# A change to a kernel

A Trainium2 kernel in Tile. Each change is traced through the code before it is run; then its result is given, and at the end why.

## The inputs

From the reference program:

~~~python
D_MODEL = 1024
BATCH = 1
SEQ = 256
DEPTH = 2
HEAD_DIM = 64
A_WIDTH = D_MODEL // 2
A_HEADS = A_WIDTH // HEAD_DIM
B_WIDTH = D_MODEL - A_WIDTH
DECAY_RANK = 64
ICL_RANK = 64
GATE_RANK = 128
CONV_WIDTH = 31
GN_EPS = 64e-5
A_PROJ = 3 * A_WIDTH + DECAY_RANK + ICL_RANK + GATE_RANK
EVEN_IN = A_PROJ + 2 * B_WIDTH
C_HEADS = D_MODEL // (2 * HEAD_DIM)
ODD_IN = 3 * D_MODEL
Q_BLOCK = 128
ROPE_THETA = 10000.0
ATTN_SCALE = HEAD_DIM ** -0.5
D_FF = 2816
N_EVEN = (DEPTH + 1) // 2
N_ODD = DEPTH // 2
kernel_name = "hybrid_rwkv7_conformer_diffattn_macaron"
_drawn_inputs = setup_inputs
def setup_inputs(seed: int = 0) -> dict:
    key = jax.random.key(seed)
    ks = iter(jax.random.split(key, 40))
    f32 = jnp.float32
    def nrm(shape, scale):
        return jax.random.normal(next(ks), shape, f32) * scale
    def gain(shape):
        return 1.0 + nrm(shape, 0.02)
    return {
        "x": nrm((BATCH, SEQ, D_MODEL), 1.0),
        "ffn_norm": gain((DEPTH, 2, D_MODEL)),
        "ffn_w_gate": nrm((DEPTH, 2, D_MODEL, D_FF), D_MODEL ** -0.5),
        "ffn_w_up": nrm((DEPTH, 2, D_MODEL, D_FF), D_MODEL ** -0.5),
        "ffn_w_down": nrm((DEPTH, 2, D_FF, D_MODEL), D_FF ** -0.5),
        "mix_norm": gain((DEPTH, D_MODEL)),
        "a_w_in": nrm((N_EVEN, D_MODEL, EVEN_IN), D_MODEL ** -0.5),
        "a_mu": jax.random.uniform(next(ks), (N_EVEN, A_PROJ), f32, 0.0, 1.0),
        "a_w0": jax.random.uniform(next(ks), (N_EVEN, A_WIDTH), f32, -3.0, 1.0),
        "a_w2": nrm((N_EVEN, DECAY_RANK, A_WIDTH), DECAY_RANK ** -0.5),
        "a_a0": nrm((N_EVEN, A_WIDTH), 0.1),
        "a_a2": nrm((N_EVEN, ICL_RANK, A_WIDTH), ICL_RANK ** -0.5),
        "a_g2": nrm((N_EVEN, GATE_RANK, A_WIDTH), GATE_RANK ** -0.5),
        "a_k_k": 0.85 + nrm((N_EVEN, A_WIDTH), 0.05),
        "a_k_a": 1.0 + nrm((N_EVEN, A_WIDTH), 0.05),
        "a_r_k": nrm((N_EVEN, A_HEADS, HEAD_DIM), 0.1),
        "a_ln_w": gain((N_EVEN, A_WIDTH)),
        "a_ln_b": nrm((N_EVEN, A_WIDTH), 0.02),
        "b_glu_bias": nrm((N_EVEN, 2 * B_WIDTH), 0.02),
        "b_dw": nrm((N_EVEN, CONV_WIDTH, B_WIDTH), CONV_WIDTH ** -0.5),
        "b_dw_bias": nrm((N_EVEN, B_WIDTH), 0.02),
        "b_ln_w": gain((N_EVEN, B_WIDTH)),
        "b_ln_b": nrm((N_EVEN, B_WIDTH), 0.02),
        "e_w_out": nrm((N_EVEN, D_MODEL, D_MODEL), D_MODEL ** -0.5),
        "c_w_in": nrm((N_ODD, D_MODEL, ODD_IN), D_MODEL ** -0.5),
        "c_q_norm": gain((N_ODD, HEAD_DIM)),
        "c_k_norm": gain((N_ODD, HEAD_DIM)),
        "c_lq1": nrm((N_ODD, HEAD_DIM), 0.1),
        "c_lk1": nrm((N_ODD, HEAD_DIM), 0.1),
        "c_lq2": nrm((N_ODD, HEAD_DIM), 0.1),
        "c_lk2": nrm((N_ODD, HEAD_DIM), 0.1),
        "c_sub_norm": gain((N_ODD, 2 * HEAD_DIM)),
        "c_w_out": nrm((N_ODD, D_MODEL, D_MODEL), D_MODEL ** -0.5),
    }
def setup_inputs(seed=0):
    import zlib
    import numpy as np
    out = dict(_drawn_inputs(seed))
    spreads = {}
    factors = {'ffn_norm': 2.993,
     'a_a0': 2.996,
     'a_k_k': 8.0,
     'a_ln_w': 6.765,
     'a_ln_b': 5.001,
     'b_glu_bias': 4.594,
     'b_ln_w': 4.812,
     'b_ln_b': 4.585,
     'c_q_norm': 6.006,
     'c_k_norm': 6.487,
     'c_lk2': 8.0,
     'c_sub_norm': 5.953}
    for name, (base, spread) in spreads.items():
        noise = np.random.default_rng([zlib.crc32(name.encode()), seed]).standard_normal(out[name].shape)
        drawn = base * np.exp(spread * noise) if base else spread * noise
        out[name] = __import__('jax').numpy.asarray(drawn.astype(out[name].dtype))
    for name, factor in factors.items():
        out[name] = (out[name] * factor).astype(out[name].dtype)
    return out
~~~

## The kernel

This version passes the check below. Parts that the changes do not touch are left out, as marked.

~~~python
import math
from contextlib import ExitStack
import numpy as np
import concourse.bass as bass
import concourse.tile as tile
from concourse import mybir
from concourse._compat import with_exitstack
from concourse.masks import make_identity
F32 = mybir.dt.float32
F32R = mybir.dt.float32r
BF16 = mybir.dt.bfloat16
AF = mybir.ActivationFunctionType
ALU = mybir.AluOpType
AX = mybir.AxisListType
P = 128
D = 1024
T = 256
DT = D // P
FF = 2816
NF = FF // P
HALF = NF // 2
AW = 512
HD = 64
NH = 8
CW = 31
KAPPA = math.exp(-0.5)
LAM_INIT = 0.8 - 0.6 * math.exp(-0.3 * 1)
_PCOLS = {}
# ... lines 29 to 36 left out
NPRM = _n
_MCOLS = {}
# ... lines 39 to 43 left out
NMSK = _n
def _masks():
    m = np.zeros((P, NMSK), np.float32)
    def put(name, a):
        o, w = _MCOLS[name]
        m[:a.shape[0], o:o + w] = a.reshape(a.shape[0], w)
    def level(s):
        i = np.arange(32)[:, None]
        j = np.arange(32)[None, :]
        m = (i // (2 * s) == j // (2 * s)) & (i % (2 * s) < s) & (j % (2 * s) >= s)
        return np.tile(m.astype(np.float32), (4, 1))
# ... lines 55 to 57 left out
    put("m_1", level(1))
    put("m_i", np.tile(np.eye(32, dtype=np.float32), (4, 1)))
    put("m_e", np.tile(np.eye(HD, dtype=np.float32), (2, 1)))
    put("m_l", np.concatenate([level(s) for s in (2, 4, 8, 16)], axis=1))
    ch = np.arange(P)[:, None, None] // HD + 2 * np.arange(4)[None, :, None]
    sel = (ch == np.arange(NH)[None, None, :]).astype(np.float32)
    put("sel", sel)
    put("selT", sel.transpose(2, 1, 0))
    c = np.arange(P) // HD
    put("blk", (c[:, None] == c[None, :]).astype(np.float32))
    return m
A_ORDER = (6, 2, 3, 0, 1, 7, 9, 8, 10, 4, 5)
LEVEL_FILL = ((1, 1), (2, 0), (3, 1), (1, 1))
PE_TAP = 16
GM_FILL, CH_FILL = 1, 0
WIDE = 9
@with_exitstack
def trunk(ctx: ExitStack, tc: tile.TileContext, x_in, gu_w, dn_w, ain_w, aout_w, cin_w, cout_w,
          lora_w, g2_w, prm_in, msk_in, qk_gain, rope, out, stop=None):
    nc = tc.nc
    V, S, G, TE = nc.vector, nc.scalar, nc.gpsimd, nc.tensor
    const = ctx.enter_context(tc.tile_pool(name="const", bufs=1))
    act = ctx.enter_context(tc.tile_pool(name="act", bufs=1))
    wp = ctx.enter_context(tc.tile_pool(name="wp", bufs=1))
    tmp = ctx.enter_context(tc.tile_pool(name="tmp", bufs=1))
    psp = ctx.enter_context(tc.tile_pool(name="psp", bufs=1, space=bass.MemoryType.PSUM))
    xT = act.tile([P, DT, T], F32, name="xT")
    prm = const.tile([P, NPRM], F32, name="prm")
    nc.sync.dma_start(out=prm, in_=prm_in)
    nc.sync.dma_start(out=xT[:, 0:4, :], in_=x_in[:, 0:4, :])
    lora = const.tile([P, AW], F32, name="lora")
    g2 = const.tile([P, AW], F32, name="g2")
    def pc(name, i):
        o, w = _PCOLS[name]
        return prm[:, o + i:o + i + 1]
    ident = const.tile([P, P], F32, name="ident")
    make_identity(nc, ident)
    ones = const.tile([P, P], F32, name="ones")
    G.memset(ones, 1.0)
    msk = const.tile([P, NMSK], F32, name="msk")
    def late_loads():
        nc.sync.dma_start(out=lora, in_=lora_w)
        nc.sync.dma_start(out=g2, in_=g2_w)
        nc.sync.dma_start(out=msk, in_=msk_in)
    def mk(name):
        o, w = _MCOLS[name]
        return msk[:, o:o + w]
# ... lines 105 to 110 left out
    def mm_ps(name, shape=(P, 512)):
        t = psp.tile([P, 512], F32, tag="mm", bufs=4, name=name)
        return t
    specs = []
    def add_gu(i):
        for f in range(NF):
            specs.append((gu_w[i, f], 2048))
    def add_dn(i):
        for d in range(DT):
            for h in range(2):
                specs.append((dn_w[i, d, h], HALF * P))
# ... lines 122 to 138 left out
    raws, his, los = {}, {}, {}
    RAW_AHEAD, SPLIT_AHEAD = 3, 1
    SPLIT = 1024
    class Parts:
        def __init__(self, parts, m):
            self.parts, self.m = parts, m
        def __getitem__(self, key):
            sl = key[1]
            i = sl.start // self.m
            return self.parts[i][:, sl.start - i * self.m:sl.stop - i * self.m]
    def emit_dma(i):
        src, n = specs[i]
        r = wp.tile([P, 2048], F32, tag="raw", bufs=3, name=f"raw{i}")
        if i == 0:
            nc.sync.dma_start(out=r[:, :512], in_=src[:, :512])
            nc.sync.dma_start(out=xT[:, 4:8, :], in_=x_in[:, 4:8, :])
            nc.sync.dma_start(out=r[:, 512:1024], in_=src[:, 512:1024])
            nc.sync.dma_start(out=r[:, 1024:], in_=src[:, 1024:])
        else:
            nc.sync.dma_start(out=r[:, :n], in_=src)
        raws[i] = r
    def shared(i):
        return 38 <= i < 53 or 129 <= i < 145
    def emit_split(i):
        n = specs[i][1]
# ... lines 164 to 166 left out
        for a in range(0, n, m):
            b = min(a + m, n)
            h = wp.tile([P, SPLIT], F32R, tag="hi", bufs=4, name=f"hi{i}_{a}")
            l = wp.tile([P, SPLIT], F32R, tag="lo", bufs=4, name=f"lo{i}_{a}")
# ... lines 171 to 180 left out
    def next_w():
        i = st["use"]
        st["use"] += 1
        while st["dma"] < min(len(specs), i + RAW_AHEAD + 1):
            emit_dma(st["dma"])
            st["dma"] += 1
# ... lines 187 to 193 left out
    xh = act.tile([P, DT, T], F32R, name="xh")
    xl = act.tile([P, DT, T], F32R, name="xl")
    ssq = act.tile([P, T], F32, name="ssq")
    def stage_x(d, gain):
        S.activation(xh[:, d, :], xT[:, d, :], AF.Copy, scale=gain)
        V.scalar_tensor_tensor(xl[:, d, :], xT[:, d, :], gain, xh[:, d, :].bitcast(F32),
                               op0=ALU.mult, op1=ALU.subtract)
    def add_sq(d):
        sq = tmp.tile([P, T], F32, tag="sq", bufs=2, name="sq")
        if d == 0:
            S.activation(ssq, xT[:, d, :], AF.Square)
        else:
            S.activation(sq, xT[:, d, :], AF.Square)
            V.tensor_tensor(ssq, ssq, sq, op=ALU.add)
    def cvec(name, val):
        t = const.tile([P, 1], F32, name=name)
        G.memset(t, val)
        return t
    eps6, eps5, epsg = cvec("eps6", 1e-6), cvec("eps5", 1e-5), cvec("epsg", 64e-5)
    def ln_exp_table():
        tc.keep_in_program_order(S.preload_act_table_set("natural_log_exp_and_others"))
    def norm_b():
        ps = mm_ps("ps_nrm")
        TE.matmul(ps[:, :T], lhsT=ones, rhs=ssq, start=True, stop=True)
        r = tmp.tile([P, T], F32, tag="rstd", bufs=1, name="rstd")
        rsqrt(r, ps[:, :T], 1.0 / D, eps6, 1e-6)
        return r
    def rsqrt(dst, src, scale, eps, eps_val):
        shape = [dst.shape[0], dst.free_size()]
        if shape[1] > 16:
            m = tmp.tile([P, T], F32, tag="rm", bufs=1, name="rm")[:shape[0], :shape[1]]
            t = tmp.tile([P, T], F32, tag="rt", bufs=1, name="rt")[:shape[0], :shape[1]]
        else:
            m = tmp.tile([P, 16], F32, tag="rms", bufs=2, name="rms")[:shape[0], :shape[1]]
            t = tmp.tile([P, 16], F32, tag="rts", bufs=2, name="rts")[:shape[0], :shape[1]]
        S.activation(dst, src, AF.Ln, bias=eps[:shape[0]], scale=scale)
        V.tensor_scalar(m, src, -0.5 * scale, -0.5 * eps_val, op0=ALU.mult, op1=ALU.add)
        S.activation(dst, dst, AF.Exp, scale=-0.5)
        V.tensor_tensor(t, dst, dst, op=ALU.mult)
        V.tensor_tensor(t, t, m, op=ALU.mult)
        V.scalar_tensor_tensor(dst, t, 1.5, dst, op0=ALU.add, op1=ALU.mult)
    def mm3(ps, wh, wl, ah, al, k, first, last):
        TE.matmul(ps, lhsT=wh, rhs=ah, start=first, stop=False)
        TE.matmul(ps, lhsT=wh, rhs=al, start=False, stop=False)
        TE.matmul(ps, lhsT=wl, rhs=ah, start=False, stop=last)
    def ffn(i, next_gain, final=False, first=False):
        with tc.tile_pool(name="hp", bufs=1) as hp:
            ffn_body(hp, next_gain, final, first)
    def ffn_body(hp, next_gain, final, first):
        hh = hp.tile([P, NF, T], F32R, name="hh")
        hl = hp.tile([P, NF, T], F32R, name="hl")
        for f in range(NF):
# ... lines 246 to 259 left out
            gu = tmp.tile([P, 2, T], F32, tag="gu", bufs=2, name="gu")
            V.tensor_tensor(gu, ps.rearrange("p (a t) -> p a t", a=2),
                            rstd.unsqueeze(1).to_broadcast([P, 2, T]), op=ALU.mult)
            sg = tmp.tile([P, T], F32, tag="silu", bufs=2, name="silu")
            S.activation(sg, gu[:, 0, :], AF.Silu)
            hf = tmp.tile([P, T], F32, tag="hf", bufs=2, name="hf")
# ... lines 266 to 270 left out
        for d in range(DT):
# ... lines 272 to 279 left out
            V.scalar_tensor_tensor(xT[:, d, :], ps[:, :T], 0.5, xT[:, d, :],
                                   op0=ALU.mult, op1=ALU.add)
            if final:
                nc.sync.dma_start(out=out[:, d, :], in_=xT[:, d, :])
# ... lines 284 to 286 left out
    def dump_x():
        nc.sync.dma_start(out=out, in_=xT)
    def out_proj(yh, yl, order, next_gain):
        ln_exp_table()
        for c in range(4):
            wh, wl = next_w()
            for j in range(2):
                d = 2 * c + j
                ps = mm_ps("ps_op")
                for n, k in enumerate(order):
                    sl = slice((j * DT + k) * P, (j * DT + k + 1) * P)
                    mm3(ps[:, :T], wh[:, sl], wl[:, sl], yh[k], yl[k], k,
                        n == 0, n == DT - 1)
                V.tensor_tensor(xT[:, d, :], ps[:, :T], xT[:, d, :], op=ALU.add)
                stage_x(d, next_gain(d))
                add_sq(d)
    def rwkv_conv(next_gain):
        with tc.tile_pool(name="rw", bufs=1) as rw, \
                tc.tile_pool(name="wps", bufs=1, space=bass.MemoryType.PSUM) as wps:
            rwkv_conv_body(rw, wps, next_gain)
    def rwkv_conv_body(rw, wps, next_gain):
        def w_ps(name):
            return wps.tile([P, 512], F32, tag="w", bufs=4, name=name)
        norm = []
        mu1 = rw.tile([P, 14], F32, name="mu1")
        o, w = _PCOLS["a_mu"]
        V.tensor_scalar(mu1, prm[:, o:o + w], -1.0, 1.0, op0=ALU.mult, op1=ALU.add)
        def wide(name, n=1024, dt=F32):
            return rw.tile([P, 1040], dt, tag="wide", bufs=WIDE, name=name)[:, :n]
        def wide2(name, dt=F32):
            return rw.tile([P, 2048], dt, tag="wide2", bufs=4, name=name)
        def strip(name, tag=None):
            return rw.tile([P, 2, NH, 32], F32, tag=tag or name, name=name)
        def tile1(name, bufs=2):
            return rw.tile([P, T], F32, tag="t1", bufs=bufs, name=name)
        def p4(t):
            return t.rearrange("p (a t) -> p a t", a=4)
        def u16(t):
            return t.rearrange("p (u t) -> p u t", u=16)
        lo2 = tmp.tile([P, 2, T], F32, tag="gu", bufs=2, name="lowrank")
        dst = {12: lo2[:, 0, :], 13: lo2[:, 1, :]}
        zs = [rw.tile([P, T + 1], F32, name=f"z{i}") for i in range(2)]
# ... lines 329 to 331 left out
        def in_parts(c, evac, order=(0, 1)):
            w, pss = [], {}
            def part(j, k0):
# ... lines 335 to 344 left out
                if k0 + 2 == DT:
                    if not norm:
                        norm.append(norm_b())
                    evac(2 * c + j, ps)
            return [lambda j=j, k=k: part(j, k) for j in order for k in range(0, DT, 2)]
        def in_pair(c, evac, order=(0, 1)):
            for f in in_parts(c, evac, order):
                f()
        filler, rest = [], []
        def fill(n, m=0):
            for queue, count in ((filler, n), (rest, m)):
                for _ in range(min(count, len(queue))):
                    queue.pop(0)()
        def evac_a(f, ps):
            z = zs[zi[0] % 2]
            zi[0] += 1
            V.tensor_tensor(z[:, 1:], ps[:, :T], norm[0], op=ALU.mult)
            S.activation(dst[f], z[:, 1:], AF.Copy, scale=mu1[:, f:f + 1])
            V.scalar_tensor_tensor(dst[f], z[:, :T], pc("a_mu", f), dst[f], op0=ALU.mult,
                                   op1=ALU.add)
        def in_wide(name, f0):
            t = wide(name)
            for i in range(4):
                dst[f0 + i] = p4(t)[:, i, :]
            return t
        in_pair(6, evac_a, (1, 0))
        sgd = rw.tile([P, T], F32, name="sgd")
        S.activation(sgd, lo2[:, 1, :], AF.Sigmoid)
        th = tmp.tile([P, T], F32, tag="hf", bufs=2, name="th")[:HD]
        S.activation(th, lo2[:HD, 0, :], AF.Tanh)
        cs, ar = wide("cs"), wide("ar")
        for out_, w, rows, rhs in ((cs, "a_w0", slice(0, HD), th), (ar, "a_a0", slice(HD, P), lo2[HD:, 0, :])):
            for h in range(2):
                ps = w_ps("ps_lr")
                for j in range(2):
                    p = 2 * h + j
                    TE.matmul(ps[:, j * T:(j + 1) * T], lhsT=lora[rows, p * P:(p + 1) * P], rhs=rhs,
                              start=True, stop=True)
                for j in range(2):
                    p = 2 * h + j
# ... lines 385 to 395 left out
        ki = tmp.tile([P, T], F32, tag="hf", bufs=2, name="ki")[:NH]
        V.tensor_scalar(ki, psn[:NH, :T], 1e-24, None, op0=ALU.max)
        S.activation(ki, ki, AF.Ln)
        S.activation(ki, ki, AF.Exp, scale=-0.5)
        ka1 = rw.tile([P, 4], F32, name="ka1")
        o, w = _PCOLS["a_k_a"]
        V.tensor_scalar(ka1, prm[:, o:o + w], -1.0, 1.0, op0=ALU.mult, op1=ALU.add)
        am = wide("am")
        for p in range(4):
# ... lines 405 to 408 left out
        G.memset(u16(scan0)[:, :, 0:1], 0.0)
        V.tensor_tensor_scan(cs, scan0, cs, 0.0, op0=ALU.mult, op1=ALU.add)
        cs3 = u16(cs)
        pt = wide("pt", 1040).rearrange("p (u t) -> p u t", u=16)
# ... lines 413 to 416 left out
        ec = rw.tile([P, 4, 3], F32, name="ec")
        V.tensor_tensor(ec, cs4[:, :, 0:3, 63], cs4[:, :, 0:3, 31], op=ALU.subtract)
        V.tensor_tensor(ec, ec, cs4[:, :, 1:4, 31], op=ALU.add)
        pi = wide("pi")
        S.activation(u16(pi), pt[:, :, 1:], AF.Exp, scale=KAPPA)
# ... lines 422 to 424 left out
        for h in range(2):
            ps = w_ps("ps_kkb")
            for j in range(2):
                TE.matmul(ps[:, j * T:(j + 1) * T], lhsT=selT[:, 2 * h + j, :], rhs=ki,
                          start=True, stop=True)
            for j in range(2):
                p = 2 * h + j
# ... lines 432 to 434 left out
        G.tensor_tensor(ar, ar, pi, op=ALU.mult)
        kb = wide2("kb").rearrange("p (u s t) -> p u s t", u=8, s=4)
        ra = wide2("ra").rearrange("p (u a t) -> p u a t", u=16, a=2)
        rat = ra.rearrange("p u a t -> p u (a t)")
        pair = lambda t: t.rearrange("p (u c t) -> p u c t", u=8, c=2)
        V.tensor_tensor(kb[:, :, 0::3, :], pair(k), pair(pi), op=ALU.mult)
        V.tensor_tensor(kb[:, :, 1:3, :], pair(kk), pair(ar), op=ALU.mult)
        pt_ = pt.rearrange("p (u c) t -> p u c t", c=2)
        ra_ = ra.rearrange("p (u c) a t -> p u c a t", c=2)
        for cp in range(2):
            V.scalar_tensor_tensor(ra_[:, :, cp, 1 - cp, :], pair(kk)[:, :, cp, :], -1.0,
                                   pt_[:, :, cp, 0:HD], op0=ALU.mult, op1=ALU.mult)
        gl = rw.tile([P, 4, CW - 1 + T], F32, tag="gl", name="gl")
        G.memset(gl[:, :, :CW - 1], 0.0)
        cv = rw.tile([P, 4, T], F32, name="cv")
        u1 = {}
        nlnw, nlnb = rw.tile([P, 4], F32, name="nlnw"), rw.tile([P, 4], F32, name="nlnb")
# ... lines 452 to 454 left out
        nbias = rw.tile([P, 4], F32, name="nbias")
        o = _PCOLS["b_glu_bias"][0] + 4
        V.tensor_scalar(nbias, prm[:, o:o + 4], -1.0, None, op0=ALU.mult)
        def ctile(name, tag="sq"):
            return tmp.tile([P, T], F32, tag=tag, bufs=2, name=name)
        def evac_b(f, ps):
            i = f - 14
            if i < 4:
                z = rw.tile([P, T], F32, tag="u1", bufs=2, name="u1")
# ... lines 464 to 466 left out
            i -= 4
            z = ctile("u2")
            V.tensor_tensor(z, ps[:, :T], norm[0], op=ALU.mult)
            S.activation(z, z, AF.Exp, bias=nbias[:, i:i + 1], scale=-1.0)
            S.activation(z, z, AF.Ln, bias=1.0)
            S.activation(z, z, AF.Exp, scale=-1.0)
            V.scalar_tensor_tensor(gl[:, i, CW - 1:], u1[i], pc("b_glu_bias", i), z, op0=ALU.add,
                                   op1=ALU.mult)
        r = in_wide("r", 0)
        in_pair(0, evac_a)
        in_pair(1, evac_a)
        for cp in range(2):
            V.tensor_tensor(ra_[:, :, cp, cp, :], pair(r)[:, :, cp, :], pt_[:, :, cp, 1:],
                            op=ALU.mult)
        rk = tmp.tile([P, 4, P], F32, tag="gu", bufs=2, name="rk")
        for p in range(4):
            S.activation(rk[:, p, :], blk, AF.Copy, scale=pc("a_r_k", p))
        G.tensor_tensor(r, r, k, op=ALU.mult)
        in_pair(7, evac_b)
        in_pair(9, evac_b)
        def q(h):
            return slice((h % 2) * HD, (h % 2 + 1) * HD)
        def hk(c):
            return slice((c % 2) * HD, (c % 2 + 1) * HD)
        def hb(c):
            return hk(c + 1)
        def ram(h, c):
            return rat[q(h), (h // 2) * 4 + c, :]
        akb = [wide2(f"akb{g}").rearrange("p (h c a t) -> p h c a t", h=NH, c=2, a=2)
               for g in range(2)]
        v = in_wide("v", 8)
        filler += in_parts(8, evac_b) + in_parts(10, evac_b)
        filler += in_parts(4, evac_a) + in_parts(5, evac_a)
        def g8(t):
            return t.rearrange("p (g h t) -> p g h t", g=2, h=NH)
        kbt = [wide(f"kbt{g}").rearrange("p (c h t) -> p c h t", c=2, h=NH) for g in range(2)]
        aa = wide2("aa").rearrange("p (g h n t) -> p g h n t", g=2, h=NH, n=2)
        av = aa[:, :, :, 0, :]
        def kb_tok(g, cp):
            ps = w_ps("ps_tok")
            for p in range(4):
                TE.transpose(ps[:, p * P:(p + 1) * P],
                             kb[:, 2 * p + g, 2 * cp:2 * cp + 2, :].rearrange("p s t -> p (s t)"), ident)
            S.copy(kbt[g][:, cp], ps.rearrange("p (h t) -> p h t", h=NH))
        def a_tok(g, cp):
            ps = w_ps("ps_tok")
            for p in range(4):
                TE.transpose(ps[:, p * P:(p + 1) * P], rat[:, 4 * p + 2 * g + cp, :], ident)
            S.copy(aa[hb(cp), g, :, 1, :], ps[hb(cp)].rearrange("p (h t) -> p h t", h=NH))
        def v_tok(g):
            fill(max(0, len(filler) - after_v[0]))
            ps = w_ps("ps_tok")
            for p in range(4):
                TE.transpose(ps[:, p * P:(p + 1) * P], p4(v)[:, p, g * P:(g + 1) * P], ident)
            for cp in range(2):
                S.copy(vg[g][hk(cp), cp], ps[hk(cp)].rearrange("p (h t) -> p h t", h=NH))
        rest += [lambda g=g, cp=cp: kb_tok(g, cp) for g in range(2) for cp in range(2)]
        rest += [lambda g=g, cp=cp: a_tok(g, cp) for g in range(2) for cp in range(2) if g + cp]
        vg = [wide(f"vg{g}").rearrange("p (c h t) -> p c h t", c=2, h=NH) for g in range(2)]
        tt = wide("tt").rearrange("p (g h t) -> p g h t", g=2, h=NH)
        gt = wide("gt")
        def av_part(g):
            ps = w_ps("ps_av")
            for h in range(NH):
                for cp in range(2):
                    TE.matmul(ps[hb(cp), h * HD:(h + 1) * HD], lhsT=akb[g][hk(cp), h, cp, 1 - cp, :],
                              rhs=vg[g][hk(cp), cp, h, :], start=True, stop=True)
            S.copy(av[:, g], ps.rearrange("p (h t) -> p h t", h=NH))
        def bon_part(h):
            ps = w_ps("ps_bon")
            for j in range(2):
                p = 2 * h + j
                TE.matmul(ps[:, j * T:(j + 1) * T], lhsT=rk[:, p, :], rhs=p4(r)[:, p, :],
                          start=True, stop=True)
            V.tensor_tensor(bon[:, h * 512:(h + 1) * 512], ps, v[:, h * 512:(h + 1) * 512],
                            op=ALU.mult)
            for p in (2 * h, 2 * h + 1):
                S.activation(p4(bon)[:, p, :], p4(bon)[:, p, :], AF.Identity, bias=pc("a_ln_b", p))
            sl = slice(h * 512, (h + 1) * 512)
            G.tensor_tensor(bon[:, sl], bon[:, sl], gt[:, sl], op=ALU.mult)
            for p in (2 * h, 2 * h + 1):
                S.activation(p4(gt)[:, p, :], p4(gt)[:, p, :], AF.Copy, scale=pc("a_ln_w", p))
        def gate_part(h):
            ps = w_ps("ps_g")
            for j in range(2):
                p = 2 * h + j
                TE.matmul(ps[:, j * T:(j + 1) * T], lhsT=g2[:, p * P:(p + 1) * P], rhs=sgd,
                          start=True, stop=True)
            sl = slice(h * 512, (h + 1) * 512)
            S.copy(gt[:, sl], ps)
        rest += [lambda: gate_part(0), lambda: gate_part(1)]
        rest += [lambda: v_tok(0), lambda: v_tok(1)]
        bon = wide("bon")
        rest += [lambda: bon_part(0), lambda: bon_part(1)]
        rest += [lambda: av_part(0), lambda: av_part(1)]
        cps = []
        def dve_taps(i, count):
            V.tensor_scalar(cv[:, i, :], gl[:, i, 0:T], pc("b_dw", i * CW), pc("b_dw_bias", i),
                            op0=ALU.mult, op1=ALU.add)
            for n in range(1, count):
                V.scalar_tensor_tensor(cv[:, i, :], gl[:, i, n:n + T], pc("b_dw", i * CW + n),
                                       cv[:, i, :], op0=ALU.mult, op1=ALU.add)
        def tap_part(n):
            if n == PE_TAP:
                cps.append(mm_ps("ps_cv"))
            dg = rw.tile([P, P], F32, tag="dg", bufs=8, name="dg")
            V.tensor_scalar(dg, ident, pc("b_dw", 3 * CW + n), None, op0=ALU.mult)
            TE.matmul(cps[0][:, :T], lhsT=dg, rhs=gl[:, 3, n:n + T], start=n == PE_TAP, stop=n == CW - 1)
            if n == CW - 1:
                dve_taps(3, PE_TAP)
                V.tensor_tensor(cv[:, 3, :], cps[0][:, :T], cv[:, 3, :], op=ALU.add)
        filler += [lambda n=n: tap_part(n) for n in range(PE_TAP, CW)]
        after_v = [CW - PE_TAP]
        with tc.manual_schedule(engines={mybir.EngineType.PE}):
            fill(8)
            for g in range(2):
                for n in range(2):
                    pss = [w_ps("ps_sc"), w_ps("ps_sc")]
                    for m in range(2):
                        for cp in range(2):
                            for hp in range(2):
                                h = 4 * n + 2 * m + hp
                                u = (h // 2) * 2 + g
                                lhs = kb[q(h), u, 2 * cp:2 * cp + 2, :]
                                TE.matmul(pss[hp][:, (2 * m + cp) * P:(2 * m + cp + 1) * P], lhsT=lhs,
                                          rhs=ram(h, 2 * g + cp), start=True, stop=True)
                    for hp in range(2):
                        V.tensor_tensor(
                            akb[g][:, 4 * n + hp:4 * n + 4:2],
                            pss[hp].rearrange("p (h c a t) -> p h c a t", h=2, c=2, a=2),
                            m_k.unsqueeze(1).to_broadcast([P, 2, 2, 2, HD]), op=ALU.mult)
            fill(6)
            def quad(i):
                return slice(32 * i, 32 * i + 32)
            ns, n_, tc_, t_ = strip("ns", "wm"), strip("n_"), strip("tc_"), strip("t_")
            wm = strip("wm")
            flat = lambda t, g: t[:, g].rearrange("p h t -> p (h t)")
            for g in range(2):
                for i in range(4):
                    S.copy(ns[quad(i), g],
                           akb[g][quad(i), :, 1 - i // 2, i // 2, 32 * (i % 2):32 * (i % 2) + 32])
                V.tensor_tensor(tc_[:, g], ns[:, g], m_1.unsqueeze(1).to_broadcast([P, NH, 32]),
                                op=ALU.mult)
                V.transpose(flat(n_, g), flat(ns, g))
                V.tensor_tensor(tc_[:, g], tc_[:, g], m_i.unsqueeze(1).to_broadcast([P, NH, 32]),
                                op=ALU.add)
                V.transpose(flat(t_, g), flat(tc_, g))
            def strips(ps, g, lhs, rhs):
                for h in range(NH):
                    for i in range(4):
                        TE.matmul(ps[quad(i), h * 32:(h + 1) * 32], lhsT=lhs[quad(i), g, h, :],
                                  rhs=rhs[quad(i), g, h, :], start=True, stop=True)
                return ps[:, :T].rearrange("p (h t) -> p h t", h=NH)
            for lv in range(4):
                for g in range(2):
                    ps = strips(w_ps("ps_w"), g, n_, tc_)
                    V.tensor_tensor(wm[:, g], ps, m_l[:, lv, :].unsqueeze(1).to_broadcast([P, NH, 32]),
                                    op=ALU.mult)
                    fill(*LEVEL_FILL[lv])
                for g in range(2):
                    ps = strips(w_ps("ps_t"), g, t_, wm)
                    V.tensor_tensor(tc_[:, g], tc_[:, g], ps, op=ALU.add)
                    V.transpose(flat(t_, g), flat(tc_, g))
                    fill(*LEVEL_FILL[lv])
            for half in range(2):
                sl = slice(64 * half + 32, 64 * half + 64)
                G.memset(tt[sl, :, :, 0:32], 0.0)
            for g in range(2):
                for i in range(4):
                    S.copy(tt[quad(i), g, :, 32 * (i % 2):32 * (i % 2) + 32], tc_[quad(i), g])
                ps = w_ps("ps_w5")
                for h in range(NH):
                    for half in range(2):
                        TE.matmul(ps[quad(2 * half + 1), h * 32:(h + 1) * 32],
                                  lhsT=akb[g][quad(2 * half), h, 1 - half, half, 32:64],
                                  rhs=t_[quad(2 * half), g, h, :], start=True, stop=True)
                for half in range(2):
                    i = quad(2 * half + 1)
                    V.tensor_copy(wm[i, g], ps[i, :T].rearrange("p (h t) -> p h t", h=NH))
                fill(3, 1)
            for g in range(2):
                ps = w_ps("ps_t5")
                for h in range(NH):
                    for half in range(2):
                        TE.matmul(ps[quad(2 * half), h * 32:(h + 1) * 32],
                                  lhsT=wm[quad(2 * half + 1), g, h, :],
                                  rhs=tc_[quad(2 * half + 1), g, h, :], start=True, stop=True)
                for half in range(2):
                    i = quad(2 * half)
                    V.tensor_copy(tt[i, g, :, 32:64], ps[i, :T].rearrange("p (h t) -> p h t", h=NH))
                fill(3, 1)
            ma = g8(wide("ma"))
            for g in range(2):
                for b in range(2):
                    ps = w_ps("ps_gm")
                    hs = slice(4 * b, 4 * b + 4)
                    for h in range(4 * b, 4 * b + 4):
                        for c in range(2 * g, 2 * g + 2):
                            n = 2 if c else 1
                            o = (h % 4) * P
                            TE.matmul(ps[hb(c), o:o + n * HD], lhsT=tt[hb(c), g, h, :],
                                      rhs=aa[hb(c), g, h, 0:n, :], start=True, stop=True)
                    pn = ps.rearrange("p (h n t) -> p h n t", h=4, n=2)
                    S.copy(vg[g][hb(0), 0, hs], pn[hb(0), :, 0, :])
                    V.tensor_copy(vg[g][hb(1), 1, hs], pn[hb(1), :, 0, :])
                    rows = slice(0, P) if g else hb(1)
                    (V.tensor_copy if b else S.copy)(ma[rows, g, hs], pn[rows, :, 1, :])
                fill(GM_FILL, 1)
            fill(0, len(rest))
            bx, by, bz, bw = w_ps("ps_x"), w_ps("ps_y"), w_ps("ps_z"), w_ps("ps_w")
            def half_ps(t, i):
                return t[:, i * T:(i + 1) * T]
            def p_a(t):
                return t.rearrange("p (a t) -> p a t", a=4)
            def kbv(c, ps):
                for h in range(NH):
                    TE.matmul(ps[q(h), (h // 2) * HD:(h // 2 + 1) * HD],
                              lhsT=kbt[c // 2][:, c % 2, h, :], rhs=vg[c // 2][:, c % 2, h, :],
                              start=h < 2 or c == 0, stop=c == 0)
            pm = rw.tile([P, 2, 4, HD], F32, tag="n_", name="pm")
            def bm(c, ps):
                for h in range(NH):
                    TE.matmul(ps[q(h), (h // 2) * HD:(h // 2 + 1) * HD],
                              lhsT=ma[hb(c), c // 2, h, :], rhs=kbt[c // 2][hb(c), c % 2, h, :],
                              start=True, stop=True)
                V.tensor_tensor(pm[:, c - 1], p_a(ps), m_e.unsqueeze(1).to_broadcast([P, 4, HD]),
                                op=ALU.add)
            def rm(c, ps):
                for h in range(NH):
                    TE.matmul(ps[q(h), (h // 2) * HD:(h // 2 + 1) * HD],
                              lhsT=ma[hb(c), c // 2, h, :],
                              rhs=akb[c // 2][hb(c), h, c % 2, c % 2, :], start=True, stop=True)
                rc = ra[:, :, c % 2].rearrange("p (a c) t -> p a c t", a=4)[:, :, c]
                V.tensor_tensor(rc, p_a(ps), rc, op=ALU.add)
            states = {}
            def step(c, ps):
                s = rw.tile([P, 4, HD], F32, tag="state", bufs=3, name="state")
                if c:
                    for h in range(NH):
                        TE.matmul(ps[q(h), (h // 2) * HD:(h // 2 + 1) * HD],
                                  lhsT=pm[q(h), c - 1, h // 2, :], rhs=states[c][q(h), h // 2, :],
                                  start=False, stop=h >= NH - 2)
                V.tensor_tensor(s, p_a(ps), ec[:, :, c:c + 1].to_broadcast([P, 4, HD]), op=ALU.mult)
                states[c + 1] = s
            def y_own(g):
                pss = [w_ps("ps_yb"), w_ps("ps_yb")]
                for h in range(NH):
                    for cp in range(2):
                        o = (h // 2) * HD
                        TE.matmul(pss[h % 2][hk(cp), o:o + HD], lhsT=akb[g][:, h, cp, cp, :],
                                  rhs=vg[g][:, cp, h, :], start=h < 2 or g + cp == 0, stop=g + cp == 0)
                return [p[:, :T] for p in pss]
            def y_state(c, pss):
                for n in range(4):
                    for hp in range(2):
                        TE.matmul(pss[hp][hk(c), n * HD:(n + 1) * HD],
                                  lhsT=ra[q(hp), 4 * n + c, c % 2, :], rhs=states[c][q(hp), n, :],
                                  start=False, stop=n == 3)
            kbv(0, half_ps(bx, 0))
            step(0, half_ps(bx, 0))
            bm(1, half_ps(bx, 1))
            bm(2, half_ps(by, 1))
            kbv(1, half_ps(by, 0))
            rm(1, half_ps(bw, 0))
            fill(CH_FILL)
            step(1, half_ps(by, 0))
            rm(2, half_ps(bz, 1))
            kbv(2, half_ps(bz, 0))
            rm(3, half_ps(bw, 1))
            fill(CH_FILL)
            step(2, half_ps(bz, 0))
            y0 = y_own(0)
            y_state(1, y0)
            y1 = y_own(1)
            y_state(2, y1)
            y_state(3, y1)
            fill(len(filler))
        def quarters(t):
            return [t[:, i * T:(i + 1) * T] for i in range(4)]
        dve_taps(0, CW)
        dve_taps(2, CW)
        i = 1
        S.activation(cv[:, i, :], gl[:, i, 0:T], AF.Identity, scale=pc("b_dw", i * CW),
                     bias=pc("b_dw_bias", i))
        for n in range(1, CW):
            tap = tile1("tap")
            S.activation(tap, gl[:, i, n:n + T], AF.Copy, scale=pc("b_dw", i * CW + n))
            G.tensor_tensor(cv[:, i, :], cv[:, i, :], tap, op=ALU.add)
        ps = mm_ps("ps_lnm")
        for i in range(4):
            TE.matmul(ps[:, :T], lhsT=ones, rhs=cv[:, i, :], start=i == 0, stop=i == 3)
        mb = ctile("lnmean", "silu")
        S.activation(mb, ps[:, :T], AF.Copy, scale=1.0 / AW)
        V.tensor_tensor(cv, cv, mb.unsqueeze(1).to_broadcast([P, 4, T]), op=ALU.subtract)
        ps = mm_ps("ps_lnv")
        for i in range(4):
            sq = ctile("lnsq")
            S.activation(sq, cv[:, i, :], AF.Square)
            TE.matmul(ps[:, :T], lhsT=ones, rhs=sq, start=i == 0, stop=i == 3)
        rl = ctile("lnr", "silu")
        rsqrt(rl, ps[:, :T], 1.0 / AW, eps5, 1e-5)
        yh2 = quarters(rw.tile([P, 4 * T], F32R, tag="gl", name="yhb"))
        yl2 = quarters(wide("ylb", dt=F32R))
        for i in range(4):
            z = cv[:, i, :]
            V.tensor_tensor(z, z, rl, op=ALU.mult)
            e = ctile("sig")
            S.activation(e, z, AF.Exp, bias=nlnb[:, i:i + 1], scale=nlnw[:, i:i + 1])
            V.tensor_scalar(z, z, pc("b_ln_w", i), pc("b_ln_b", i), op0=ALU.mult, op1=ALU.add)
            S.activation(e, e, AF.Ln, bias=1.0)
            S.activation(e, e, AF.Exp, scale=-1.0)
# ... lines 778 to 781 left out
        ya = wide("ya")
        yhl = wide2("yhl", dt=F32R)
        yah, yal = yhl[:, :4 * T], yhl[:, 4 * T:]
        yh, yl = quarters(yah), quarters(yal)
        for g in range(2):
            y = [p.rearrange("p (h t) -> p h t", h=4) for p in (y0, y1)[g]]
            yg = rw.tile([P, 4, 2, HD], F32, tag=("tc_", "t_")[g], name="yg")
            mean = rw.tile([P, 2, 4], F32, tag="gn", bufs=4, name="gmean")
            for hp in range(2):
                V.tensor_reduce(mean[:, hp], y[hp], axis=AX.X, op=ALU.add)
            V.tensor_scalar(mean, mean, 1.0 / HD, None, op0=ALU.mult)
            for hp in range(2):
# ... lines 794 to 797 left out
            sq = tmp.tile([P, NH, HD], F32, tag="gu", bufs=2, name="gsq")
            S.activation(sq, y8, AF.Square)
            var = rw.tile([P, NH], F32, tag="gn", bufs=4, name="gvar")
            V.tensor_reduce(var, sq, axis=AX.X, op=ALU.add)
            rs = rw.tile([P, NH], F32, tag="gn", bufs=4, name="grs")
            rsqrt(rs, var, 1.0 / HD, epsg, 64e-5)
            V.tensor_tensor(y8, y8, rs.unsqueeze(2).to_broadcast([P, NH, HD]), op=ALU.mult)
            ps = w_ps("ps_yt")
            for p in range(4):
                TE.transpose(ps[:, p * P:(p + 1) * P], yf[:, p * P:(p + 1) * P], ident)
            cols = lambda t: p4(t)[:, :, g * P:(g + 1) * P]
            V.tensor_tensor(cols(ya), p4(ps), cols(gt), op=ALU.mult)
            V.tensor_tensor(cols(ya), cols(ya), cols(bon), op=ALU.add)
            S.copy(cols(yah), cols(ya))
            V.tensor_tensor(cols(yal), cols(ya), cols(yah).bitcast(F32), op=ALU.subtract)
        for half, (ah, al) in enumerate(((yh2, yl2), (yh, yl))):
            if half:
                ln_exp_table()
            for c in range(2):
                wh, wl = next_w()
                for j in range(4):
                    d = 4 * c + j
                    ps = mm_ps("ps_op")
                    for k in range(4):
                        sl = slice((j * 4 + k) * P, (j * 4 + k + 1) * P)
                        mm3(ps[:, :T], wh[:, sl], wl[:, sl], ah[k], al[k], k, k == 0, k == 3)
                    V.tensor_tensor(xT[:, d, :], ps[:, :T], xT[:, d, :], op=ALU.add)
                    if half:
                        stage_x(d, next_gain(d))
                        add_sq(d)
    def attention(next_gain):
        with tc.tile_pool(name="at", bufs=1) as at, \
                tc.tile_pool(name="aps", bufs=1, space=bass.MemoryType.PSUM) as aps:
            attention_body(at, aps, next_gain)
    def attention_body(at, aps, next_gain):
        lq = at.tile([P, 2], F32, name="lq")
# ... lines 834 to 836 left out
        ps = mm_ps("ps_lam")
        TE.matmul(ps[:, :2], lhsT=ones, rhs=lq, start=True, stop=True)
        le = at.tile([P, 2], F32, name="le")
        S.activation(le, ps[:, :2], AF.Exp)
        nlam = at.tile([P, 1], F32, name="nlam")
        V.tensor_tensor(nlam, le[:, 1:2], le[:, 0:1], op=ALU.subtract)
        V.tensor_scalar(nlam, nlam, -LAM_INIT, None, op0=ALU.add)
        gn = at.tile([P, 2, HD], F32, name="gn")
        nc.scalar.dma_start(out=gn, in_=qk_gain.unsqueeze(0).to_broadcast([P, 2, HD]))
        rp = at.tile([P, 2, 2, 32], F32, name="rp")
        nc.scalar.dma_start(out=rp, in_=rope)
        ctab = at.tile([P, 2, 2, HD], F32, name="ctab")
        stab = at.tile([P, 2, 2, HD], F32, name="stab")
# ... lines 850 to 857 left out
        cmask = at.tile([P, P], BF16, name="cmask")
        G.memset(cmask, 0.0)
        G.affine_select(out=cmask, in_=cmask, pattern=[[-1, P]], compare_op=ALU.is_ge, fill=-1e30,
                        base=0, channel_multiplier=1)
        idb = at.tile([P, P], BF16, name="idb")
        V.tensor_copy(idb, ident)
        sub = at.tile([P, 1], F32, name="sub")
        V.tensor_scalar(sub, pc("c_sub_norm", 0), 1.0 - LAM_INIT, None, op0=ALU.mult)
        yh = [at.tile([P, T], F32R, name=f"oh{i}") for i in range(DT)]
        yl = [at.tile([P, T], F32R, name=f"ol{i}") for i in range(DT)]
        vv = at.tile([P, 2, D], F32, name="vv")
        aT = at.tile([P, NH, 3, P], F32, name="aT")
        def t_ps(name):
            return aps.tile([P, 512], F32, tag="t", bufs=2, name=name)
        def proj():
            wh, wl = next_w()
            ps = mm_ps("ps_qkv")
            for i in range(2):
                o = ps[:, i * T:(i + 1) * T]
                xs = slice(i * P, (i + 1) * P)
                for k in range(DT):
                    sl = slice(k * T, (k + 1) * T)
                    TE.matmul(o, lhsT=xh[:, k, xs], rhs=wh[:, sl], start=k == 0, stop=False)
                    TE.matmul(o, lhsT=xh[:, k, xs], rhs=wl[:, sl], start=False, stop=False)
                    TE.matmul(o, lhsT=xl[:, k, xs], rhs=wh[:, sl], start=False, stop=k == DT - 1)
            return ps
        rst = at.tile([P, 2], F32, name="rst")
        rst2 = at.tile([P, 2], F32, name="rst2")
        def token_norm():
            ps = mm_ps("ps_nrm")
            for i in range(2):
                TE.matmul(ps[:, 2 * i:2 * i + 2], lhsT=ssq[:, i * P:(i + 1) * P], rhs=ones[:, :2],
                          start=True, stop=True)
            rsqrt(rst, ps[:, 0:4:2], 1.0 / D, eps6, 1e-6)
            V.tensor_tensor(rst2, rst, rst, op=ALU.mult)
            V.tensor_scalar(rst2, rst2, 1.0 / HD, None, op0=ALU.mult)
        started = []
        def rot(w, dstT):
            ps = proj()
            if not started:
                started.append(True)
                token_norm()
            sq = at.tile([P, 2, 4, HD], F32, tag="zs", bufs=2, name="zs")
            S.activation(sq.rearrange("p i a t -> p (i a t)"), ps, AF.Square)
            ss = at.tile([P, 2, 4], F32, tag="ss", bufs=4, name="ss")
            V.tensor_reduce(ss, sq, axis=AX.X, op=ALU.add)
            V.tensor_tensor(ss, ss, rst2.unsqueeze(2).to_broadcast([P, 2, 4]), op=ALU.mult)
            f = at.tile([P, 2, 4], F32, tag="ss", bufs=4, name="f")
            rsqrt(f.rearrange("p i a -> p (i a)"), ss.rearrange("p i a -> p (i a)"), 1.0, eps6, 1e-6)
            V.tensor_tensor(f, f, rst.unsqueeze(2).to_broadcast([P, 2, 4]), op=ALU.mult)
            z = at.tile([P, 2, 4, HD], F32, tag="z", bufs=2, name="z")
# ... lines 909 to 912 left out
            o = at.tile([P, 2, 4, HD], F32, tag="zo", bufs=2, name="zo")
            b = at.tile([P, 2, 4, HD], F32, tag="zs", bufs=2, name="zb")
# ... lines 915 to 920 left out
            V.tensor_tensor(o, z, ctab[:, w].unsqueeze(2).to_broadcast([P, 2, 4, HD]), op=ALU.mult)
            V.tensor_tensor(o, o, b, op=ALU.add)
            pt = t_ps("ps_qkt")
            for h in range(2):
# ... lines 925 to 928 left out
        def qk(pair):
            qT = at.tile([P, 2, T], F32, tag="qT", bufs=2, name="qT")
            kT = at.tile([P, 2, T], F32, tag="kT", bufs=2, name="kT")
            rot(0, qT)
            rot(1, kT)
            return pair, qT, kT
        def softmax(pair, qT, kT):
            for j in range(2):
                h = 2 * pair + j
                sc = aps.tile([P, 2, 512], F32, tag="sc", bufs=1, name="ps_sc")
                for i in range(2):
                    nk = (i + 1) * P
                    o0 = i * P
                    for c in range(2):
                        cs = slice(c * HD, (c + 1) * HD)
                        TE.matmul(sc[:, c, o0:o0 + nk], lhsT=qT[cs, j, i * P:(i + 1) * P],
                                  rhs=kT[cs, j, :nk], start=True, stop=False)
                    for c in range(2):
                        TE.matmul(sc[:, c, o0 + nk - P:o0 + nk], lhsT=idb, rhs=cmask,
                                  start=False, stop=True)
                mx = at.tile([P, 2, 2], F32, tag="sm", bufs=6, name="mx")
                V.tensor_reduce(mx[:, 0], sc[:, :, :P], axis=AX.X, op=ALU.max)
                V.tensor_reduce(mx[:, 1], sc[:, :, P:3 * P], axis=AX.X, op=ALU.max)
                V.tensor_scalar(mx, mx, -(HD ** -0.5), None, op0=ALU.mult)
                p = at.tile([P, 2, 3 * P], F32, tag="p", bufs=3, name="p")
                sm = at.tile([P, 2, 2], F32, tag="sm", bufs=6, name="sm")
# ... lines 955 to 970 left out
        def value(pair):
            ps = proj()
            for i in range(2):
                S.activation(vv[:, i, pair * T:(pair + 1) * T], ps[:, i * T:(i + 1) * T], AF.Copy,
                             scale=rst[:, i:i + 1])
        def attend(pair):
# ... lines 977 to 985 left out
            sq = at.tile([P, 4, P], F32, tag="zs", bufs=2, name="osq")
            S.activation(sq, po4, AF.Square)
            ss = at.tile([P, 4], F32, tag="sm", bufs=6, name="os")
            V.tensor_reduce(ss, sq, axis=AX.X, op=ALU.add)
            rs = at.tile([P, 4], F32, tag="sm", bufs=6, name="ors")
            rsqrt(rs, ss, 1.0 / P, eps5, 1e-5)
            o = at.tile([P, 4, P], F32, tag="zo", bufs=2, name="o")
# ... lines 993 to 1043 left out
    def cols(w, c):
        k, n = w.shape[-2:]
        return w.reshape(w.shape[:-2] + (k // P, P, n // c, c))
# ... lines 1047 to 1051 left out
    def pair(w):
        k, n = w.shape
        return w.reshape(DT, P, n // 256, 2, P).transpose(2, 1, 3, 0, 4).reshape(n // 256, P, 2048)
# ... lines 1055 to 1080 left out
def _emit(nc, tc, aps, out, stop=None):
    trunk(tc, aps["x"], aps["gu"], aps["dn"], aps["ain"], aps["aout"], aps["cin"], aps["cout"],
          aps["lora"], aps["g2"], aps["prm"], aps["msk"], aps["gain"], aps["rope"], out, stop=stop)
def kernel(**inputs):
# ... lines 1085 to 1089 left out
    for name, arr in host.items():
        arrays[f"in_{name}_dram"] = arr
        aps[name] = nc.dram_tensor(f"in_{name}_dram", arr.shape, mybir.dt.from_np(arr.dtype),
                                   kind="ExternalInput").ap()
    out = nc.dram_tensor("out_0_dram", (P, DT, T), F32, kind="ExternalOutput").ap()
# ... lines 1095 to 1100 left out
~~~

## The check

Each version is built for the chip and then run in the instruction-level simulator with its race detector on. The run must end, and the outputs must be finite and agree with the reference within bounds. A version can fail by a data race, a semaphore race, a deadlock, NaN or inf, wrong values, a read of memory that it has not written, or a refusal by the build. The simulator fills memory that was never written with NaN and refuses most reads of bytes that still belong to an earlier tile. Tile gives a tile its slot at its first write; tiles of one tag take their slots in the order in which the code first writes them, while other ready work may be reordered; a deadlock over slots is found when the kernel is built.

## Change 1, to the kernel above

~~~diff
--- before.py
+++ after.py
@@ -67,9 +67,9 @@
     put("blk", (c[:, None] == c[None, :]).astype(np.float32))
     return m
 A_ORDER = (6, 2, 3, 0, 1, 7, 9, 8, 10, 4, 5)
-LEVEL_FILL = ((1, 1), (2, 0), (3, 1), (1, 1))
-PE_TAP = 16
-GM_FILL, CH_FILL = 1, 0
+LEVEL_FILL = ((2,0),(1,1),(3,0),(2,1))
+PE_TAP = 14
+GM_FILL, CH_FILL = 2, 1
 WIDE = 9
 @with_exitstack
 def trunk(ctx: ExitStack, tc: tile.TileContext, x_in, gu_w, dn_w, ain_w, aout_w, cin_w, cout_w,
@@ -148,7 +148,7 @@
             return self.parts[i][:, sl.start - i * self.m:sl.stop - i * self.m]
     def emit_dma(i):
         src, n = specs[i]
-        r = wp.tile([P, 2048], F32, tag="raw", bufs=3, name=f"raw{i}")
+        r = wp.tile([P, 2048], F32, tag="raw", bufs=2, name=f"raw{i}")
         if i == 0:
             nc.sync.dma_start(out=r[:, :512], in_=src[:, :512])
             nc.sync.dma_start(out=xT[:, 4:8, :], in_=x_in[:, 4:8, :])
@@ -500,7 +500,7 @@
         def g8(t):
             return t.rearrange("p (g h t) -> p g h t", g=2, h=NH)
         kbt = [wide(f"kbt{g}").rearrange("p (c h t) -> p c h t", c=2, h=NH) for g in range(2)]
-        aa = wide2("aa").rearrange("p (g h n t) -> p g h n t", g=2, h=NH, n=2)
+        aa = rw.tile([P, 2048], F32, name="aa").rearrange("p (g h n t) -> p g h n t", g=2, h=NH, n=2)
         av = aa[:, :, :, 0, :]
         def kb_tok(g, cp):
             ps = w_ps("ps_tok")
@@ -521,7 +521,7 @@
             for cp in range(2):
                 S.copy(vg[g][hk(cp), cp], ps[hk(cp)].rearrange("p (h t) -> p h t", h=NH))
         rest += [lambda g=g, cp=cp: kb_tok(g, cp) for g in range(2) for cp in range(2)]
-        rest += [lambda g=g, cp=cp: a_tok(g, cp) for g in range(2) for cp in range(2) if g + cp]
+        rest += [lambda g=g, cp=cp: a_tok(g, cp) for g in range(2) for cp in range(2)]
         vg = [wide(f"vg{g}").rearrange("p (c h t) -> p c h t", c=2, h=NH) for g in range(2)]
         tt = wide("tt").rearrange("p (g h t) -> p g h t", g=2, h=NH)
         gt = wide("gt")
@@ -643,7 +643,7 @@
                 for half in range(2):
                     i = quad(2 * half + 1)
                     V.tensor_copy(wm[i, g], ps[i, :T].rearrange("p (h t) -> p h t", h=NH))
-                fill(3, 1)
+                fill(2, 1)
             for g in range(2):
                 ps = w_ps("ps_t5")
                 for h in range(NH):
@@ -654,7 +654,7 @@
                 for half in range(2):
                     i = quad(2 * half)
                     V.tensor_copy(tt[i, g, :, 32:64], ps[i, :T].rearrange("p (h t) -> p h t", h=NH))
-                fill(3, 1)
+                fill(2, 1)
             ma = g8(wide("ma"))
             for g in range(2):
                 for b in range(2):
@@ -753,8 +753,11 @@
             S.activation(tap, gl[:, i, n:n + T], AF.Copy, scale=pc("b_dw", i * CW + n))
             G.tensor_tensor(cv[:, i, :], cv[:, i, :], tap, op=ALU.add)
         ps = mm_ps("ps_lnm")
-        for i in range(4):
-            TE.matmul(ps[:, :T], lhsT=ones, rhs=cv[:, i, :], start=i == 0, stop=i == 3)
+        cvs = ctile("cvsum", "silu")
+        G.tensor_tensor(cvs, cv[:, 0, :], cv[:, 1, :], op=ALU.add)
+        for i in (2, 3):
+            G.tensor_tensor(cvs, cvs, cv[:, i, :], op=ALU.add)
+        TE.matmul(ps[:, :T], lhsT=ones, rhs=cvs, start=True, stop=True)
         mb = ctile("lnmean", "silu")
         S.activation(mb, ps[:, :T], AF.Copy, scale=1.0 / AW)
         V.tensor_tensor(cv, cv, mb.unsqueeze(1).to_broadcast([P, 4, T]), op=ALU.subtract)
~~~

### Trace

1. Hunks, in order.
- `LEVEL_FILL`, `PE_TAP` 16→14, `GM_FILL, CH_FILL`: pop counts of `filler` and `rest`, the tap split, tags "dg" and "mm".
- Tag "raw": bufs 3→2, 8192 bytes freed per partition.
- `aa` leaves tag "wide2" for its own tile in `rw`, 8192 bytes added.
- `rest` gains `a_tok(0, 0)`: one more "w" PSUM tile, a write to `aa[hb(0), 0, :, 1, :]`.
- Two `fill(3, 1)` become `fill(2, 1)`, after ps_w5 and after ps_t5.
- The LayerNorm mean: three GpSimd adds into `cvs` (tag "silu"), then one matmul.

2. Space. 8192 bytes leave `wp` and 8192 enter `rw`, so the total during `rwkv_conv` is unchanged. `cvs` uses an existing tag at its existing size.

3. Tag "raw". `next_w(i)` emits DMAs up to i+3. With two slots, raw2 waits for the release of raw0, raw3 for raw1, and in general raw i+3 for raw i+1. A raw tile is released by its split, which needs only its own DMA and "hi"/"lo" slots freed by matmuls on earlier weights. The wait chain points backwards in i, so the printed lines form no cycle. The ends of `emit_split` and `next_w` are left out.

4. Queue contents. Each `in_parts` gives 2 × 4 = 8 items. `filler` holds 32 projection items plus taps 14..30, 49 in all (47 before). `rest` now holds: 1-4 `kb_tok`, 5-8 `a_tok`, 9-10 `gate_part`, 11-12 `v_tok`, 13-14 `bon_part`, 15-16 `av_part`. Before the change it held 15 items, with `av_part` at 14-15.

5. Pop counts (filler, rest), cumulative. `fill(8)` and `fill(6)` give (14, 0). Each level calls `fill` four times.
- Before: lv0 (18, 4), lv1 (26, 4), lv2 (38, 8), lv3 (42, 12), w5 loop (47, 14), t5 loop (47, 15). Both `av_part` calls were traced ahead of the ps_gm loop.
- After: lv0 (22, 0), lv1 (26, 4), lv2 (38, 4), lv3 (46, 8), w5 loop (49, 10), t5 loop (49, 12).
- In the ps_gm loop, g=0 ends by popping item 13 and g=1 item 14. Items 15 and 16 run only at `fill(0, len(rest))`, after the loop.

6. Who writes what the ps_gm matmuls read? The operand is `rhs=aa[hb(c), g, h, 0:n, :]`, with n=1 for c=0 and n=2 otherwise, so index 0 of the n axis is always included. That index is `av = aa[:, :, :, 0, :]`. Its only writer is `S.copy(av[:, g], ...)` in `av_part`. `a_tok` writes `aa[hb(cp), g, :, 1, :]`, index 1 only.
- First trip g=0, b=0, h=0, c=0: `aa[64:128, 0, 0, 0:1, :]`, 64 floats per partition, with no earlier write under the name `aa`.
- Middle trip g=0, h=4, c=1: partitions 0:64, index 0 unwritten, index 1 written by item 6.
- Last trip g=1, h=7, c=3: index 0 is still unwritten, since `av_part(1)` is item 16.
Tile derives dependencies from trace order, so it places the later `av_part` copy after these reads. The accesses are ordered, which rules out a race, and all 32 matmuls read `av` before it is written on every schedule.

7. What the read meets. `rw` opens after `hp` has closed, and `hp` held `hh` and `hl`, 2 × 22 × 256 × 4 = 45056 bytes. If `aa` lies on those bytes, the simulator refuses the read as belonging to an earlier tile. If it lies beyond them, the bytes are the NaN fill, which passes through `pn[..., 0, :]` into `vg`, then `kbv`, `y_own` and the output. The printed lines do not fix the address. In both cases the first event is the read of bytes that `aa` never received.

8. Could a slot deadlock stop the build earlier? Tag "wide" has 9 slots, and the first-write order changed. It is now `r`, `v` (filler item 20, in lv0), `kbt0`, `kbt1`, `tt` (the memset), `gt`, `vg0`, `vg1`, `ma`: nine live tiles at ps_gm g=0, given that `cs`, `ar`, `k`, `kk`, `am`, `scan0`, `pt`, `pi` have no printed readers this late. `bon` is a tenth, first written by VectorE in item 13. The last reader of `tt` is the ps_gm matmul at g=1, b=1. PE reaches it in manual order after the `bon_part(0)` matmuls, holding ps_bon and two ps_gm tiles, 3 of the 4 "w" slots. The evacuations of the g=0 tiles do not touch `bon`. `manual_schedule` names only PE, so VectorE work may pass the waiting `bon` write. `tt` is released and `bon` takes its slot. Before the change `ma` waited on `r` or `v` in a similar way; the new wait is longer but resolves.

9. Tag "wide2" now holds `kb`, `ra`, `akb0`, `akb1`; `yhl` later takes a slot that is free by then, `kb` having been last read in item 4.

10. Other moved reads. `v_tok(0)` runs with `filler` empty, `max(0, 0 - 17)` = 0, and `v` is complete at filler item 32 in lv2. `bon_part` follows both `gate_part` calls. `kb_tok` items 1-4 precede `kbv`. `av_part` reads `vg[g][hk(cp), cp]`, written by items 11-12. All of these hold.

11. `a_tok(0, 0)` transposes `rat[:, 4p, :]`. Both halves were written: `ra_[:, :, 0, 1, :]` from `kk` and `ra_[:, :, 0, 0, :]` from `r`. Its output is not read, because n=1 at c=0. It does no harm by itself, but it shifts items after it by one place.

12. Taps. `start=n == PE_TAP` opens the group at n=14, stop comes at n=30, and `dve_taps(3, 14)` covers 0..13, so each of the 31 taps is counted once. `gl[:, 3]` is finished at filler item 16, ahead of item 33. The `fill(CH_FILL)` and `GM_FILL` pops find `filler` empty, and `min(count, len(queue))` makes them no-ops.

13. `cvs`. All operands are in SBUF, as GpSimd requires, and each add reads the same partitions that the previous one wrote, under Tile's dependencies. The first add writes the whole tile before any read. Tag "silu" has two slots: `cvs`, `mb`, then `rl`, which waits for `cvs`, released by the ps_lnm matmul that precedes the variance. The sum over four blocks and then over partitions equals the former accumulation up to fp32 rounding.

14. Weighing. Space, slots, taps and the mean close. The one fault found is certain on every schedule: the new fill counts leave `av_part` behind the ps_gm loop. The version is forecast to fail at the first ps_gm matmul, reading `aa[64:128, 0, 0, 0:1, :]` before any write. NaN in the output ranks second, as the form the same read takes if those bytes were never owned by an earlier tile. A build deadlock over "wide" ranks third.

Verdict before the run: it reads memory that it has not written, or goes out of bounds (chance of passing: 2 in 100).

### Result

The version read memory that it had not written, or went out of bounds.

~~~text
RuntimeError: Attempt to read data for sbuf tensor aa_3006 (id: 378) accessed memory that's uninitialized
~~~

## Trying a fix

Step 6 found this fault. The message's `aa_3006` is the tile `aa`, and its uninitialized bytes are the `av` half. A repair must trace items 13 to 16 before the ps_gm loop; draining `rest` there keeps all the new counts.

~~~diff
--- before.py
+++ after.py
@@ -656,4 +656,5 @@
                     V.tensor_copy(tt[i, g, :, 32:64], ps[i, :T].rearrange("p (h t) -> p h t", h=NH))
                 fill(2, 1)
+            fill(0, len(rest))
             ma = g8(wide("ma"))
             for g in range(2):
~~~

Both `av_part` copies now precede all ps_gm reads. The drain pops four items, each holding one "w" tile until VectorE or ScalarE empties it. The "wide" order becomes `bon` ninth and `ma` tenth; `ma` can take the slot of `r` or `v`, both last read in `bon_part(1)`, ahead of ps_gm. Space is unchanged. The remaining risk is a fault in the taps, `cvs` or "raw" that the first one hid, and the trace found none. Chance of passing: 92 in 100.

The patched version passed the check.

The pass confirms that `av_part` was the one fault the check met; it was not run on a chip. The patch cures it by placing the writer ahead of the reads. Not all of items 13 to 16 had to move, as the try says: only the `av_part` calls write the missing bytes, and `av_part(1)` is needed only before the g=1 trip. The two `bon_part` calls move along because `fill` pops `rest` in order. It also pulls `bon_part` ahead, giving up the chance to spread both `bon_part` calls over the ps_gm loop: there `fill(GM_FILL, 1)` and the later `fill(0, len(rest))` now find nothing. No other printed place needs mending.

## Why change 1 failed

The rule comes from the code: `fill` pops closures from `rest` while the kernel is traced, so the pop counts decide where each write stands in program order.

The original kernel was protected by its counts: 4 × (1+0+1+1) = 12 pops in the levels plus 4 after them, 16 for 15 items.

By the code a chip would be harmed (not run): the matmuls would multiply stale SBUF bytes into `vg`, and so into the output.

The trace in hindsight. Steps 5 and 6 decided it, and both hold.

The first result settles two doubts. The kernel was built, so the "wide" deadlock weighed in steps 8 and 14 did not occur. The read was refused as uninitialized, so no NaN travelled on to the output as step 7 allowed.

Step 3 rested on the left-out ends of `emit_split` and `next_w`, step 8 on unprinted readers and a guess about VectorE reordering, step 12 on the partly printed `evac_b`. The patched version keeps the two "raw" slots, the taps of step 12 and the `cvs` sum of step 13, and passed with them together; none was run alone. Its "wide" order differs from step 8's, with `bon` now ahead of `ma`.

To carry over. When a change alters the pop counts or the contents of a queue of deferred closures, recount the cumulative pops and check that each queued writer is popped before the first reader that needs its bytes is traced, whether that reader is inline or queued.
